# A change to a kernel

A Trainium2 kernel in raw Bass. Each change is traced through the code before it is run; then its result is given, and at the end why.

## The inputs

From the reference program:

~~~python
D_MODEL = 1024
BATCH = 1
SEQ = 512
DEPTH = 1
D_MIX = D_MODEL
CONV_CH = D_MIX // 2
CONV_WIDTH = 31
FOX_HEADS = 8
FOX_HEAD_DIM = 64
FOX_WIDTH = FOX_HEADS * FOX_HEAD_DIM
Q_BLOCK = 128
N_MEM = 256
MEM_HEADS = 4
MEM_HEAD_DIM = 128
MEM_INNER = MEM_HEADS * MEM_HEAD_DIM
D_FF = 4 * D_MODEL
EPS = 1e-6
NEG_INF = -1e30
IN_COLS = 2 * CONV_CH + 3 * FOX_WIDTH + FOX_HEADS
DEPTH_2 = 2
N_MIXERS = 2
N_MLA_LAYERS = (DEPTH_2 + 1) // N_MIXERS
N_HYENA_LAYERS = DEPTH_2 // N_MIXERS
MLA_HEADS = 8
QK_NOPE_DIM = 128
QK_ROPE_DIM = 64
V_HEAD_DIM = 128
Q_LORA_RANK = 384
KV_LORA_RANK = 256
MLA_IN_DIM = Q_LORA_RANK + KV_LORA_RANK + QK_ROPE_DIM
ROPE_THETA = 10000.0
HYENA_ORDER = 2
HYENA_EMB_DIM = 33
HYENA_FILTER_WIDTH = 64
HYENA_FAST_DECAY = 0.3
HYENA_SLOW_DECAY = 1.5
HYENA_TARGET = 1e-2
SHORT_CONV_WIDTH = 3
D_FF_2 = 2816
FFN_CONV_WIDTH = 3
NORM_EPS = 1e-5
RMS_EPS = 1e-6
DEEPNORM_ALPHA = (2.0 * DEPTH_2) ** 0.25
DEEPNORM_BETA = (8.0 * DEPTH_2) ** -0.25
def setup_inputs(seed=0):
    out = dict(first_inputs(seed))
    for name, value in second_inputs(seed + 1).items():
        if name != "x":
            out[name + "_2"] = value
    return out
def setup_inputs(seed=0):
    import zlib
    import numpy as np
    out = dict(_drawn_inputs(seed))
    spreads = {}
    factors = {'mla_g_q_2': 8.0,
     'mla_g_kv_2': 8.0,
     'hy_freq_2': 4.566,
     'hy_d_bias_2': 4.884,
     'ln1_b_2': 2.675}
    for name, (base, spread) in spreads.items():
        noise = np.random.default_rng([zlib.crc32(name.encode()), seed]).standard_normal(out[name].shape)
        drawn = base * np.exp(spread * noise) if base else spread * noise
        out[name] = __import__('jax').numpy.asarray(drawn.astype(out[name].dtype))
    for name, factor in factors.items():
        out[name] = (out[name] * factor).astype(out[name].dtype)
    return out
~~~

## The kernel

This version passes the check below. Parts that the changes do not touch are left out, as marked.

~~~python
from contextlib import ExitStack
import numpy as np
import concourse.bass as bass
from concourse import mybir
F = mybir.dt.float32
R = mybir.dt.float32r
I32 = mybir.dt.int32
ALU = mybir.AluOpType
ACT = mybir.ActivationFunctionType
AX = mybir.AxisListType.X
S = 512
D = 1024
# ... lines 13 to 37 left out
CHUNKS = [
# ... lines 39 to 42 left out
    *[("w_mq", i, 2048) for i in range(2)], *[("w_mo", i, 2048) for i in range(2)],
    *[("w_up", i, 2048) for i in range(16)], *[("w_down", i, 2048) for i in range(16)],
    *[("mla_in", i, 2048) for i in range(3)],
# ... lines 46 to 55 left out
CH = {}
# ... lines 57 to 59 left out
THIRD = {CH["w_mv"][1]: (64, 72), CH["w_mq"][0]: (32, 40), CH["w_up"][1]: (72, 80), CH["mla_in"][1]: (48, 80),
         CH["mla_o"][-1] + 2: (60, 68), CH["hy_o"][-1] + 2: (60, 68), CH["down2_0"][-1] + 2: (76, 84)}
PIECES = {CH["w_mq"][1], CH["w_mo"][0], *THIRD}
# ... lines 63 to 66 left out
    def then_inc(self, sem, n):
        return self
QUIET = Quiet()
class Values:
# ... lines 71 to 79 left out
    def now(self, sem):
        return sem, self.count.get(id(sem), 0)
    def at(self, *name):
        if not self.final:
            return None, 0
        return self.value[name]
# ... lines 86 to 88 left out
    def wait_ge(self, sem, value):
        if self.eng is None or self.passed.get(id(sem), 0) >= value:
            return
        self.eng.wait_ge(sem, value)
        self.passed[id(sem)] = value
# ... lines 94 to 141 left out
        self.n, self.order, self.slot, self.before = n, [], {}, {}
# ... lines 143 to 145 left out
        self.before[name] = self.order[k - self.n] if k >= self.n else None
# ... lines 147 to 195 left out
def build(nc, t):
# ... lines 197 to 202 left out
    with es:
        psum = [es.enter_context(nc.psum_tensor(f"ps{i}", [128, 512], F)) for i in range(8)]
        acc, act_tile, dve_tile, pool_tile = sem("acc"), sem("act_tile"), sem("dve_tile"), sem("pool_tile")
# ... lines 206 to 216 left out
        V = Values()
        up, at, now = V.up, V.at, V.now
# ... lines 219 to 289 left out
        Y1 = sb("Y1", A + 101, [128, 8, 512])
# ... lines 291 to 337 left out
        def bank(*group):
            return psum[bank_of[group]]
# ... lines 340 to 358 left out
        def tensor_program(pe):
# ... lines 360 to 387 left out
            def column_sum(parts, nb=4, first=0):
                for group, ap, need, freed, done in parts:
                    ps = bank(*group) if group in begun else open_bank(*group, hold=True)
                    pe.wait_ge(*at(*need))
                    for b in range(nb):
                        ins = pe.mm(ps[:, b:b + 1], ap[:, blk(first + b)], ONE[:, 0:1], group not in begun and b == 0,
                                    done is not None, shared=True)
                    begun.add(group)
                    if freed and done:
                        ins.then_inc(*up(acc, ("tf", *freed), done))
                    elif freed:
                        ins.then_inc(*up(acc, ("tf", *freed)))
                    elif done:
                        ins.then_inc(*up(acc, done))
                    if done:
                        close(*group)
# ... lines 404 to 531 left out
            column_sum([(("xcol",), DG, ("xacc", 7), None, ("xcol",))])
# ... lines 533 to 626 left out
            for h in range(8):
# ... lines 628 to 632 left out
                if h == 6:
                    column_sum([(("cq2",), CO2[:, 0, :], ("c2acc", 3), None, ("cq2",))])
# ... lines 635 to 639 left out
                if h == 5:
# ... lines 641 to 643 left out
                    column_sum([(("ms",), MSQ[:, 0, :], ("msum", 1), None, ("ms",))], nb=2)
# ... lines 645 to 649 left out
            def post(s, name):
                reserve("yp", s)
                close("yp", s)
                column_sum([(("ys", s), DG, ("yacc", s, 5), None, None),
# ... lines 654 to 661 left out
                for b in range(2):
                    for k in range(4):
                        kk = 4 * c + k
                        ins = pe.mm3(vb[b][:], HMH[kk][:, blk(b)], HML[:, kk, blk(b)], wh[:, 512 * k:512 * k + 512],
                                     wl[:, 512 * k:512 * k + 512], kk == 0, kk == 7)
                    if c == 1:
                        ins.then_inc(*up(acc, ("mv", b), *[("w_used", n)] * b))
                if c == 0:
                    ins.then_inc(*up(acc, ("w_used", n)))
            def mem_q(n):
                w = CH["w_mq"][1]
                wh, wl = chunk(w)
                ps = open_bank("mq", n)
                for k in range(8):
                    col = (2 * k + n % 2) * 128
                    pe.wait_ge(*at("hn", 1, k))
                    ins = pe.mm3(ps[:], wh[:, col:col + 128], wl[:, col:col + 128], *feat(k), k == 0, k == 7)
                ins.then_inc(*up(acc, ("mq", n), *[("w_used", w)] * (n % 2)))
            def mem_s(h):
                for i in range(4):
                    c = 256 * (i % 2)
                    if c == 0:
                        ps = open_bank("ms_", h, i // 2)
                    pe.wait_ge(*at("qm", h))
                    pe.wait_ge(*at("km", h))
                    ins = pe.mm3(ps[:, c:c + 256], QMH[:, h, blk(i)], QML[:, h, blk(i)], KMH[:, h, :], KML[:, h, :],
                                 True, True)
                    if c:
                        ins.then_inc(*up(acc, ("ms_", h, i // 2)))
            def mem_t(h):
                for j in range(2):
                    ps = open_bank("mt", h, j)
                    for i in range(4):
                        pe.wait_ge(*at("mp", h, i))
                        ins = pe.turn(ps[:, blk(i)], PM[h % 2][:, i, blk(j)], IDT[:])
                    ins.then_inc(*up(acc, ("mt", h, j)))
            def mem_pv(h):
                ps = open_bank("mo", h)
                for j in range(2):
                    pe.wait_ge(*at("pm", h, j))
                    pe.wait_ge(*at("vm", j))
                    ins = pe.mm3(ps[:], VMH[:, j, blk(h)], VML[:, j, blk(h)], PMH[h % 2][:, j, :], PML[h % 2][:, j, :],
                                 j == 0, j == 1)
                ins.then_inc(*up(acc, ("mo", h)))
            wh, wl = chunk(CH["w_mq"][0])
            ps = [open_bank("mq", n, hold=True) for n in range(2)]
            for k in range(8):
                for n in range(2):
                    col = (2 * k + n) * 128
                    pe.wait_ge(*at("hn", 1, k))
                    ins = pe.mm3(ps[n][:], wh[:, col:col + 128], wl[:, col:col + 128], *feat(k), k == 0, k == 7)
# ... lines 713 to 732 stand in the diff
            def after_up(n):
                if n == 2:
                    column_sum([(("st", 2), Y2[:, 0, :], ("hacc", 2, 7), None, ("st", 2))])
                if n == 3:
                    spread("rs", 2, slot=4)
            gemm("up", CH["w_up"], 8, 2, feat, lambda k: ("hn", 2, k), after_up)
            def down(group, chunks, after):
                ps = [open_bank(group, m) for m in range(8)]
                def step(m, k, kk, wh, wl):
                    col = kk * 1024 + 128 * m
                    pe.wait_ge(*at(group, "in", k))
                    return pe.mm3(ps[m][:], wh[:, col:col + 128], wl[:, col:col + 128], MRH[k % 5][:], MRL[k % 5][:],
                                  k == 0, k == 2 * len(chunks) - 1)
                for c, n in enumerate(chunks[:-1]):
                    wh, wl = chunk(n)
                    for kk in range(2):
                        k = 2 * c + kk
                        for m in range(8):
                            ins = step(m, k, kk, wh, wl)
                        ins.then_inc(*up(acc, (group, "used", k), *[("w_used", n)] * kk))
                wh, wl = chunk(chunks[-1])
                for m in range(8):
                    for kk in range(2):
                        ins = step(m, 2 * len(chunks) - 2 + kk, kk, wh, wl)
                    ins.then_inc(*up(acc, (group, m), *[("w_used", chunks[-1])] * (m == 7)))
                    if after:
                        after(m)
            down("dn", CH["w_down"], None)
            post(3, "y3")
            def swap(*group, src, need):
                ps = open_bank(*group)
                pe.wait_ge(*at("swap"))
                pe.wait_ge(*at(*need))
                pe.mm(ps[:], SWAP[:], src, True, True).then_inc(*up(acc, group))
            def within_in(n, k):
                if (n, k) == (4, 3):
                    column_sum([(("cqs",), DG, ("cqadd", 1), None, None),
                                (("cqs",), tmp("cq", 2), ("cqsq", 2), ("cq", 2), ("cqs",))])
                if (n, k) == (5, 0):
                    spread("nq", slot=12)
            gemm("mi", CH["mla_in"], 8, 2, feat, lambda k: ("hn", 3, k), within=within_in)
            swap("kx", src=KRS[:], need=("krs",))
            column_sum([(("cvs",), tmp("cq", n), ("cqsq", n), ("cq", n), ("cvs",) if n == 4 else None)
                        for n in (3, 4)])
            def mla_uq(p):
                n = CH["uq"][p]
                wh, wl = chunk(n)
                for m in range(3):
                    ps = open_bank("uq", p, m)
                    for k in range(3):
                        col = (k * 3 + m) * 128
# ... lines 784 to 864 left out
            def mean_sums(d, k, c=None):
                for h in (None,) if d % 2 else (0, 1) if c is None else (c,):
                    ds = ("ds", d, h)
                    column_sum([(ds, X[:, k, :], ("cx", d, k, *piece(c)), None, ds if k == 7 else None)],
                               4 if h is None else 2, 2 * (h or 0))
            def square_sums(d, c, *tiles):
                dq = ("dq", d, c)
                for k in tiles:
                    if k == 5:
                        column_sum([(dq, DG, ("qacc", d, 5), None, None)], 4 if c is None else 2, 2 * (c or 0))
                    else:
                        column_sum([(dq, tmp("dc", d, k), ("dcq", d, k, *piece(c)), None if c == 0 else ("dc", d, k),
# ... lines 877 to 973 left out
        def scalar_program(act):
            done = [0]
            def weights(n):
                while done[0] <= min(n, len(CHUNKS) - 1):
                    i = done[0]
                    done[0] += 1
                    cols, s = CHUNKS[i][2], i % 2
                    act.wait_ge(*at("w_land", i))
                    if i >= 2 and i not in THIRD:
                        act.wait_ge(*at("w_used", i - 2))
                    act.copy(place(i)[0][:, 0:cols], W32[s][:, 0:cols]).then_inc(*up(w_high, ("w_high", i)))
            def out(*names):
                return up(act_tile, *names)
# ... lines 987 to 1093 left out
            act.wait_ge(*now(act_tile))
            act.act(e1, e1, ACT.Exp, -1.0).then_inc(*out())
            act.wait_ge(*now(act_tile))
# ... lines 1097 to 1106 left out
            act.wait_ge(*now(act_tile))
# ... lines 1108 to 1173 left out
            for h in range(8):
# ... lines 1175 to 1185 left out
                if h == 7:
                    for j in range(4):
# ... lines 1188 to 1190 left out
                        act.wait_ge(*now(act_tile))
                        high(HH[:, j, :], CO[:, j, :], ("cat", j))
                    mem_k_high(0)
                    weights(CH["w_out"][0])
                    fox_high(7)
                qk_high(h + 4)
                if h == 4:
                    act.wait_ge(*at("mem"))
                    act.act(MSQ[:], MX[:], ACT.Square, ROOT_D).then_inc(*out(("msq",)))
                if h == 5:
                    for j in range(4):
                        act.wait_ge(*at("xc", j))
                        act.act(CO2[:, j, :], CO[:, j, :], ACT.Square, 512.0 ** -0.5).then_inc(*out(("csq", j)))
                    root(("ms",), 24, "eps6", 2)
                    weights(13)
                if h == 6:
                    for k in range(8):
                        act.wait_ge(*at("mnt", k))
                        act.wait_ge(*at("fo", 6))
                        high(HMH[k], tmp("mn", k)[:, 0:256], ("hm", k))
            mem_k_high(1)
            def y_out(s, name, Y, group, n, *need):
                act.wait_ge(*at(group, n))
                for x in need:
                    act.wait_ge(*at(*x))
                act.copy(Y[:, n, :], bank(group, n)[:]).then_inc(*out(("y", s, n)))
                act.wait_ge(*at("tf", *ring.before[name, n]))
                act.act(tmp(name, n)[:], bank(group, n)[:], ACT.Square, ROOT_D).then_inc(
                    *out(("ysq", s, n), ("free", group, n)))
            def post(s, Y, g2, *need):
                for k in range(8):
                    act.wait_ge(*at("xr", s, k))
                    for x in need:
                        act.wait_ge(*at(*x))
                    if k and g2 is None:
                        high(HH[:, k, :], X[:, k, :], ("hn", s, k))
                    elif k:
                        act.act(HH[:, k, :], X[:, k, :], ACT.Identity, par(g2, k)).then_inc(*out(("hn", s, k, "hi")))
                    if g2 is not None:
                        act.act(Y[:, k, :], X[:, k, :], ACT.Square, ROOT_D).then_inc(*out(("hsq", s, k)))
            roots_next()
            for c, n in enumerate(CH["w_out"]):
                weights(n + 1)
                for m in range(2):
                    y_out(1, "y1", Y1, "wo", 2 * c + m, ("fo", 7))
                    if (c, m) == (3, 0):
                        weights(CH["w_mv"][1])
            root(("ys", 1), 8, "eps6")
            act.wait_ge(*at("wo", 7))
            weights(CH["w_mq"][0])
            post(1, Y1, "g_mem_pre", ("wo", 7))
            act.wait_ge(*at("mv", 1))
            for b in range(2):
# ... lines 1244 to 1251 stand in the diff
                slot = 32 * (h % 2) + 160
                for i in range(4):
                    if h >= 2:
                        act.wait_ge(*at("mt", h - 2, 1))
                    act.wait_ge(*at("max", "ms_", h))
                    act.act(PM[h % 2][:, i, :], bank("ms_", h, i // 2)[:, 256 * (i % 2):256 * (i % 2) + 256], ACT.Exp,
                            SM[:, 20 + i:21 + i], SM[:, slot + i:slot + i + 1], SM[:, slot + 4 + i:slot + 5 + i]).then_inc(
                        *out(("exp", "ms_", h, i), *[("free", "ms_", h, i // 2)] * (i % 2)))
            def mem_norm(h):
                for i in range(2):
                    s, p = 32 * (h % 2) + 168 + i, PM[h % 2][:, i, :]
                    act.wait_ge(*at("rcp", "ms_", h))
                    act.act(p, p, ACT.Identity, SM[:, s:s + 1]).then_inc(*out(("mp", h, i)))
            def mem_turned(h):
                for j in range(2):
                    act.wait_ge(*at("mt", h, j))
                    if h >= 2:
                        act.wait_ge(*at("mo", h - 2))
                    high(PMH[h % 2][:, j, :], bank("mt", h, j)[:], ("pm", h, j))
# ... lines 1271 to 1296 stand in the diff
                weights(n + 1)
                for m in range(4):
                    y_out(2, "y2", Y2, "wm", 4 * c + m, ("mo", 3))
                    if (c, m) == (1, 0):
                        weights(CH["w_up"][1])
            root(("ys", 2), 8, "eps6")
            post(2, Y2, "g_mlp_pre", ("mq", 3))
            def down_high(group, k, *need):
                act.wait_ge(*at(group, "mid", k))
                for x in need:
                    act.wait_ge(*at(*x))
                if k >= 5:
                    act.wait_ge(*at(group, "used", k - 5))
                high(MRH[k % 5][:], MID[:, k, :], (group, "in", k))
            def down(group, chunks, total, evac):
                for c, n in enumerate(chunks[:-1]):
                    if 2 * c + 3 < total:
                        down_high(group, 2 * c + 3)
                    weights(n + 1)
                    if 2 * c + 4 < total:
                        down_high(group, 2 * c + 4)
                weights(chunks[-1] + (2 if chunks[-1] + 2 in THIRD else 1))
                for m in range(8):
                    evac(m)
            for c, n in enumerate(CH["w_up"]):
                weights(n + 1)
                if c == 1:
                    root(("st", 2), 0, "eps6")
                    scale_out(2)
                for k in {13: (0,), 14: (1, 2)}.get(c, ()):
                    down_high("dn", k)
# ... lines 1328 to 1333 stand in the diff
            act.wait_ge(*now(act_tile))
            act.act(CS[:], AN2[:], ACT.Sin, -1.0, par("halfpi")).then_inc(*out(("cosine",)))
            roots_next()
            def q_high(n):
                act.wait_ge(*at("nqt", n))
                high(CQH[:, n, :], tmp("nq", n)[:], ("cqn", n))
            for c, n in enumerate(CH["mla_in"]):
                weights(n + 1)
                for m in (2 * c, 2 * c + 1):
                    i = m - 1
                    act.wait_ge(*at("mi", m))
                    if m:
                        for k in range(8):
                            act.wait_ge(*at("xr", 3, k))
                        act.copy(CQF[:, i, :], bank("mi", m)[:]).then_inc(*out(("cqf", i)))
                        act.wait_ge(*at("tf", *ring.before["cq", i]))
                        act.act(tmp("cq", i)[:], bank("mi", m)[:], ACT.Square, (384.0 if i < 3 else 256.0) ** -0.5).then_inc(
                            *out(("cqsq", i), ("free", "mi", m)))
                    else:
                        act.wait_ge(*at("angle"))
                        act.copy(KRS[:], bank("mi", 0)[:]).then_inc(*out(("krs",)))
                    if m == 3:
                        root(("cqs",), 8, "eps6")
                    if m == 4:
                        q_high(0)
                        q_high(1)
            q_high(2)
            weights(CH["uq"][0])
            root(("cvs",), 16, "eps6")
            act.wait_ge(*at("rkt"))
            high(KRH[:], AN2[:], ("kr",))
            weights(CH["uq"][0] + 1)
            def query(p):
                act.wait_ge(*at("uq", p, 2))
                if p:
                    act.wait_ge(*at("qx", p - 1))
                act.copy(QRS[:], bank("uq", p, 2)[:]).then_inc(*out(("qrs", p)))
            def nope(p):
                weights(CH["uq"][p] + 1)
                for m in range(2):
                    act.wait_ge(*at("uq", p, m))
                    if p:
                        act.wait_ge(*at("ls", 2 * p - 1, 3))
                    else:
                        act.wait_ge(*at("nqt", 2))
                    high(QNH[:, m, :], bank("uq", p, m)[:], ("qn", p, m))
            def rotated(p):
                act.wait_ge(*at("rqt", p))
                for m in range(2):
                    hd = slice(64 * m, 64 * m + 64)
                    high(QR[m][hd, :], tmp("rq", p)[hd, :], ("qr", p, m))
            query(0)
# ... lines 1386 to 1575 left out
        def vector_program(dve):
            taps = [0]
            def out(*names):
                return up(dve_tile, *names)
            def weights(n):
                cols, s = CHUNKS[n][2], n % 2
                h = cols // 2
                dve.wait_ge(*at("w_high", n))
                dve.low(WL[s][:, h:cols], W32[s][:, h:cols], WH[s][:, h:cols]).then_inc(*up(w_low2, ("w_low2", n)))
# ... lines 1585 to 1596 left out
            def reduce_angle(arg, P, *names):
                kq = TMP[4][0:P, :]
                dve.wait_ge(*now(dve_tile))
                dve.ts(kq, arg, 1.0 / TWO_PI, MAGIC, ALU.mult, ALU.add).then_inc(*out())
                dve.wait_ge(*now(dve_tile))
                dve.ts(kq, kq, MAGIC, None, ALU.subtract).then_inc(*out())
                for c in (C1, C2, C3):
                    dve.wait_ge(*now(dve_tile))
                    dve.stt(arg, kq, -c, arg, ALU.mult, ALU.add).then_inc(*out())
                dve.wait_ge(*now(dve_tile))
                dve.ts(arg, arg, PI_IN, -PI_IN, ALU.min, ALU.max).then_inc(*out(*names))
            def layer(l):
                for c in range(2):
                    p = slice(256 * c, 256 * c + 256)
                    arg, kq = bank("mlp", l, c)[0:64, 0:256], TMP[4][0:64, p]
                    dve.wait_ge(*now(dve_tile))
                    dve.wait_ge(*at("mlp", l, c))
                    dve.ts(arg, arg, SM[0:64, 192 + l:193 + l], SM[0:64, 196:197], ALU.add, ALU.mult).then_inc(*out())
                    dve.wait_ge(*now(dve_tile))
                    dve.ts(kq, arg, MAGIC, None, ALU.add).then_inc(*out())
                    dve.wait_ge(*now(dve_tile))
# ... lines 1618 to 1698 left out
            dve.wait_ge(*now(dve_tile))
# ... lines 1700 to 1762 left out
            def maximum(group, nk, scale, slot):
# ... lines 1764 to 1767 left out
                dve.wait_ge(*now(dve_tile))
# ... lines 1769 to 1772 left out
            def fox_max(h):
                s = 32 * (h % 2) + 160
                for i in range(4):
                    dve.wait_ge(*at("fs", h, max(i, 1)))
                    dve.rmax(SM[:, s + i:s + i + 1], logits(h, i)).then_inc(*out())
                    if i:
                        mx = SM[:, s + (0 if i == 1 else i):s + i + 1]
                        dve.wait_ge(*now(dve_tile))
# ... lines 1781 to 1812 left out
                    for j in range(4):
                        low(HL[:, j, :], CO[:, j, :], HH[:, j, :], ("cat", j))
                    mem_k_low(0)
                    weights(CH["w_out"][0])
                fox_low(h)
                qk_out(h + 4)
                if h == 4:
                    convolve(200, 3)
                if h == 5:
                    dve.wait_ge(*at("cmu"))
                    for j in range(4):
                        dve.stt(CO[:, j, :], bank("cmu")[:], -1.0 / 512, CO[:, j, :], ALU.mult, ALU.add).then_inc(
                            *out(("xc", j), *[("free", "cmu")] * (j == 3)))
                    inverse(("ms",), 24, [("col", "mr")], 2)
                if h == 6:
                    dve.wait_ge(*at("crs"))
                    for j in range(4):
                        dve.tt(CO[:, j, :], CO[:, j, :], bank("crs")[:], ALU.mult).then_inc(
                            *out(("xn_", j), *[("free", "crs")] * (j == 3)))
                    dve.wait_ge(*at("mrs"))
                    for k in range(8):
                        vacant("mn", k)
                        dve.stt(tmp("mn", k)[:, 0:256], MX[:, k, :], par("g_memkv", k), RS[:, 0:256], ALU.mult,
                                ALU.mult).then_inc(*out(("mnt", k)))
            mem_k_low(1)
            def post(s, Y, g, g2):
                inverse(("ys", s), 8, [("col", "rps", s)])
                dve.wait_ge(*at("free", *earlier["yp", s]))
                for k in range(10):
                    if k < 8:
                        yn = Y[:, k, :] if k > 1 else bank("yp", s)[:]
                        dve.wait_ge(*at("rps", s))
                        dve.wait_ge(*at("y", s, k))
                        if k == 1:
                            dve.wait_ge(*at("xr", s, 0))
                        dve.stt(yn, Y[:, k, :], par(g, k), bank("rps", s)[:], ALU.mult, ALU.mult).then_inc(
                            *out(("yn", s, k), *[("free", "rps", s)] * (k == 7)))
                    if k < 2:
                        dve.wait_ge(*at("yn", s, k))
                        dve.tt(X[:, k, :], X[:, k, :], yn, ALU.add).then_inc(
                            *out(("xr", s, k), *[("free", "yp", s)] * k))
                    if k == 0:
                        dve.wait_ge(*at("xr", s, 0))
                        if g2 is None:
                            dve.cast(HH[:, 0, :], X[:, 0, :]).then_inc(*out(("hn", s, 0, "hi")))
                        else:
                            dve.ts(HH[:, 0, :], X[:, 0, :], par(g2), None, ALU.mult).then_inc(*out(("hn", s, 0, "hi")))
                    if k == 0 or k > 2:
                        j = max(k - 2, 0)
                        dve.wait_ge(*at("hn", s, j, "hi"))
                        if g2 is None:
                            dve.low(HL[:, j, :], X[:, j, :], HH[:, j, :]).then_inc(*out(("hn", s, j)))
# ... lines 1865 to 1872 stand in the diff
                    dve.tt(Y[:, 0, :], Y[:, 0, :], Y[:, k, :], ALU.add).then_inc(*out(("hacc", s, k)))
# ... lines 1874 to 1890 stand in the diff
                for i in (2, 3):
                    p = PM[h % 2][:, i, :]
                    dve.ts(p, p, SM[:, s + 8 + i:s + 9 + i], None, ALU.mult).then_inc(*out(("mp", h, i)))
            def mem_low(h):
                for j in range(2):
                    low(PML[h % 2][:, j, :], bank("mt", h, j)[:], PMH[h % 2][:, j, :], ("pm", h, j),
                        ("free", "mt", h, j))
            def mem_out(h):
# ... lines 1899 to 1921 stand in the diff
            def down_low(group, k):
                low(MRL[k % 5][:], MID[:, k, :], MRH[k % 5][:], (group, "in", k))
            inverse(("st", 2), 0, [("col", "rs", 2)])
            for n in range(32):
                dve.wait_ge(*at("up", n))
                dve.wait_ge(*at("rscale", 2))
                vacant("up", n)
                tm = tmp("up", n)
                dve.tt(tm[:], bank("up", n)[:], RS[:], ALU.mult).then_inc(*out(("free", "up", n)))
                dve.wait_ge(*now(dve_tile))
                dve.stt(MID[:, n, :], tm[:], 0.0, tm[:], ALU.max, ALU.mult).then_inc(
                    *out(("dn", "mid", n), ("tf", "up", n)))
                if 27 <= n < 30:
                    down_low("dn", n - 27)
            for k in range(3, 32):
                down_low("dn", k)
            post(3, Y3, "g_mlp_post", None)
            dve.wait_ge(*at("pos"))
            dve.cast(ANG[:], POSI[:]).then_inc(*out())
            dve.wait_ge(*now(dve_tile))
            dve.ts(ANG[:], ANG[:], par("inv"), None, ALU.mult).then_inc(*out())
            reduce_angle(ANG[:], 128, ("angle",))
            dve.wait_ge(*at("sine"))
            dve.ts(SN[:], SN[:], par("sgn"), None, ALU.mult).then_inc(*out(("tab",)))
            def normed(name, group, k, src, g, hi, lo, ready, last):
                dve.wait_ge(*at(group))
                vacant(name, k)
                dve.stt(tmp(name, k)[:], src, par(g, k), bank(group)[:], ALU.mult, ALU.mult).then_inc(
                    *out((name + "t", k), *[("free", group)] * last))
                if k:
                    low_part(name, k - 1, ready)
                if last:
                    low_part(name, k, ready)
            def low_part(name, k, ready):
                hi, lo = (CQH, CQL) if name == "nq" else (CVH, CVL)
                low(lo[:, k, :], tmp(name, k)[:], hi[:, k, :], (ready, k), ("tf", name, k))
            dve.wait_ge(*at("cosine"))
            dve.wait_ge(*at("krs"))
            dve.tt(AN2[:], bank("mi", 0)[:], CS[:], ALU.mult).then_inc(*out(("free", "mi", 0)))
            inverse(("cqs",), 8, [("col", "nq")])
            for k in range(3):
                dve.wait_ge(*at("cqf", k))
                normed("nq", "nq", k, CQF[:, k, :], "g_q", CQH[:, k, :], CQL[:, k, :], "cqn", k == 2)
            def rope(plain, copied, swapped, dst, name):
                x = bank(*swapped)[:]
                if plain:
                    dve.wait_ge(*at(*copied))
                    dve.tt(dst, bank(*plain)[:], CS[:], ALU.mult).then_inc(*out(("free", *plain)))
                dve.wait_ge(*at(*swapped))
                dve.tt(x, x, SN[:], ALU.mult).then_inc(*out())
                dve.wait_ge(*now(dve_tile))
                dve.tt(dst, dst, x, ALU.add).then_inc(*out(name, ("free", *swapped)))
# ... lines 1974 to 1998 left out
            def mla_max(h):
                slot = 32 * (h % 2) + 160
                for i in range(4):
# ... lines 2002 to 2004 left out
                    dve.wait_ge(*now(dve_tile))
# ... lines 2006 to 2054 left out
            def moments(d, c):
# ... lines 2056 to 2060 left out
                dve.wait_ge(*now(dve_tile))
                dve.tt(sq, mu, mu, ALU.mult).then_inc(*out())
                dve.wait_ge(*now(dve_tile))
# ... lines 2064 to 2151 left out
            def ffn(l):
                for n in range(44):
# ... lines 2154 to 2159 left out
                    dve.wait_ge(*now(dve_tile))
                    dve.stt(o, q[:, 1:513], par(cw, 3 * j + 1), o, ALU.mult, ALU.add).then_inc(*out())
                    dve.wait_ge(*now(dve_tile))
# ... lines 2163 to 2182 left out
            for n in range(24):
# ... lines 2184 to 2187 left out
                dve.wait_ge(*now(dve_tile))
                dve.stt(y[:], q[:, 1:513], par("w_short", 3 * n + 1), y[:], ALU.mult, ALU.add).then_inc(*out())
                dve.wait_ge(*now(dve_tile))
# ... lines 2191 to 2203 left out
            for o in range(2):
# ... lines 2205 to 2230 left out
                for m in range(8):
# ... lines 2232 to 2240 left out
                    dve.wait_ge(*now(dve_tile))
                    dve.tt(v1, v1, ps[:, 256:512], ALU.add).then_inc(*out())
                    dve.tt(v2, v2, ps[:, 256:512], ALU.subtract).then_inc(*out(("zv", o, m), ("free", "zi", o, m)))
                    if m % 2 == 0:
                        dve.wait_ge(*now(dve_tile))
# ... lines 2246 to 2263 left out
        def pool_program(pool):
            done = [0]
            def weights(n):
                while done[0] <= min(n, len(CHUNKS) - 1):
                    i = done[0]
                    done[0] += 1
                    cols, s = CHUNKS[i][2] // (2 if i in SHARED else 1), i % 2
                    pool.wait_ge(*at("w_high", i))
                    step = 512 if i in PIECES else cols
                    for q in range(0, cols, step):
                        p = slice(q, q + step)
                        ins = pool.low(place(i)[1][:, p], W32[s][:, p], place(i)[0][:, p])
                    ins.then_inc(*up(w_low, ("w_low", i)))
            def out(*names):
                return up(pool_tile, *names)
# ... lines 2279 to 2313 left out
                    if k > 1:
                        pool.wait_ge(*at(*name, k - 1))
                    pool.wait_ge(*at(*need, 0))
                    pool.wait_ge(*at(*need, k))
                    names = [("tf", *freed, i) for i in ((0, 1) if k == 1 else (k,))] if freed else []
                    pool.tt(dst, tile(0) if k == 1 else dst, tile(k), ALU.add).then_inc(*out((*name, k), *names))
            add_up(DG[:], lambda k: tmp("xs", k)[:], 7, ("xsq",), ("xacc",), ("xs",))
            weights(3)
            def gate(j):
                pool.wait_ge(*at("sig", j))
                pool.tt(tmp("sg", j)[:], tmp("sg", j)[:], RS[:], ALU.mult).then_inc(*out(("sgm", j)))
            gate(0)
            weights(4)
            gate(1)
            for k in range(28, 36):
                pool.wait_ge(*at("kd", k))
            pool.wait_ge(*at("f"))
            pool.fill(QA[:].bitcast(F), 1.0).then_inc(*out(("qa",)))
            pool.fill(KA[:].bitcast(F), 1.0).then_inc(*out(("ka",)))
            weights(5)
            gate(2)
            weights(6)
            gate(3)
            weights(12)
            pool.wait_ge(*at("msq"))
            for q in (4, 2, 1):
                pool.tt(MSQ[:, 0:q, :], MSQ[:, 0:q, :], MSQ[:, q:2 * q, :], ALU.add).then_inc(*out(("msum", q)))
                if q > 1:
                    pool.wait_ge(*at("msum", q))
            for j in range(1, 4):
                pool.wait_ge(*at("tap", j, 30))
                if j > 1:
                    pool.wait_ge(*at("cacc", j - 1))
                pool.tt(DG[:], CO[:, 0, :] if j == 1 else DG[:], CO[:, j, :], ALU.add).then_inc(*out(("cacc", j)))
            add_up(CO2[:, 0, :], lambda j: CO2[:, j, :], 3, ("csq",), ("c2acc",))
            weights(13)
            for k in range(8):
                pool.wait_ge(*at("hm", k, "hi"))
                pool.low(HML[:, k, :], tmp("mn", k)[:, 0:256], HMH[k]).then_inc(*out(("hm", k), ("tf", "mn", k)))
            def squares(s, name, start, end):
                add_up(DG[:], lambda n: tmp(name, n)[:], min(end, 5), ("ysq", s), ("yacc", s), (name,), start)
            def post(s, Y):
                for k in range(2, 8):
                    pool.wait_ge(*at("yn", s, k))
                    pool.tt(X[:, k, :], X[:, k, :], Y[:, k, :], ALU.add).then_inc(*out(("xr", s, k)))
            for c, n in enumerate(CH["w_out"]):
                weights(n + 1)
                squares(1, "y1", max(2 * c, 1), 2 * c + 1)
            weights(CH["w_mq"][0])
            post(1, Y1)
            for c, n in enumerate(CH["w_mo"]):
                weights(n + 1)
# ... lines 2366 to 2372 stand in the diff
            weights(CH["mla_in"][1] + 1)
            add_up(DG[:], lambda n: tmp("cq", n)[:], 1, ("cqsq",), ("cqadd",), ("cq",))
            def deep(d, start, end):
                add_up(DG[:], lambda k: tmp("dc", d, k)[:], min(end, 5), ("dcq", d), ("qacc", d), ("dc", d),
                       max(start, 1))
            def deep_norm(d, ahead):
                weights(ahead)
                for c in range(2):
                    p = tokens(c)
                    for k in POOL_LOW:
                        pool.wait_ge(*at("x1", d, k, *piece(c)))
                        pool.low(HL[:, k, p], X[:, k, p], HH[:, k, p]).then_inc(*out(("hn", 4 + d, k, *piece(c))))
            def deep_norm_whole(d, ahead):
                weights(ahead)
                for k in (1, 3, 4, 6):
                    pool.wait_ge(*at("hn", 4 + d, k, "hi"))
                    pool.low(HL[:, k, :], X[:, k, :], HH[:, k, :]).then_inc(*out(("hn", 4 + d, k)))
            def pads(l):
                pool.wait_ge(*at("rstd", 2 * l, 1))
                for q in PADB:
                    pool.fill(q[:, 0:1], 0.0)
                for q in PADB:
                    ins = pool.fill(q[:, 513:514], 0.0)
                ins.then_inc(*out(("pads", l)))
            for n, (start, end) in zip(CH["mla_o"], ((0, -1), (0, 0), (1, 4), (5, 7))):
                weights(n + 1)
                deep(0, start, end)
            deep_norm(0, CH["mla_o"][-1] + 2)
            pads(0)
            weights(CH["down2_0"][-1] + 1)
            deep(1, 0, 7)
            deep_norm_whole(1, CH["down2_0"][-1] + 2)
            pool.wait_ge(*at("rstd", 1, None))
            for q in PADH:
                pool.fill(q[:, 0:1], 0.0)
            for q in PADH:
                ins = pool.fill(q[:, 513:514], 0.0)
            ins.then_inc(*out(("hpads",)))
            def z_turn(o, j, *need):
                a, b, tm = VG[0][:, j, 0:256], VG[0][:, j, 256:512], tmp("zt", o, j)
                pool.wait_ge(*at(*need))
                pool.wait_ge(*at("tf", *ring.before["zt", o, j]))
                pool.tt(tm[:, 0:256], a, b, ALU.add)
                pool.tt(tm[:, 256:512], a, b, ALU.subtract).then_inc(*out(("zs", o, j)))
            for c, n in enumerate(CH["hy_in"]):
                weights(n + 1)
                for i in (2 * c, 2 * c + 1):
                    if 10 <= i < 18:
                        z_turn(0, i - 10, "hyu", i - 10)
            for o in range(2):
                weights(CH["dft_z"][o] + 1)
                for m in range(4):
# ... lines 2425 to 2444 left out
            for n, (start, end) in zip(CH["hy_o"], ((0, -1), (0, 0), (1, 4), (5, 7))):
                weights(n + 1)
                deep(2, start, end)
# ... lines 2448 to 2463 left out
            def weights(*chunks):
                for n in chunks:
                    name, i, cols = CHUNKS[n]
                    if n >= 2:
                        sp.wait_ge(*at("w_high", n - 2))
                        sp.wait_ge(*at("w_low", n - 2))
                        if n - 2 in SHARED:
                            sp.wait_ge(*at("w_low2", n - 2))
                    sp.dma(W32[n % 2][:, 0:cols], t[name][i]).then_inc(*up(w_land[n % 2], ("w_land", n), by=16))
# ... lines 2473 to 2602 left out
def layout(v):
# ... lines 2604 to 2623 left out
    o["w_mq"] = cut(v["w_mq"][0], 8, 2)
    o["w_mo"] = cut(v["w_mo"][0], 4, 4)
    o["w_up"] = cut(v["w_up"][0], 8, 2)
    o["w_down"] = rows(v["w_down"][0], 2)
    mi = v["mla_w_in_2"][0]
    kr = mi[:, 640:704]
    o["mla_in"] = cut(np.concatenate([kr, kr, mi[:, 0:640]], 1), 8, 2)
# ... lines 2631 to 2731 left out
~~~

## The check

Each version is built for the chip and then run in the instruction-level simulator with its race detector on. The run must end, and the outputs must be finite and agree with the reference within bounds. A version can fail by a data race, a semaphore race, a deadlock, NaN or inf, wrong values, a read of memory that it has not written, or a refusal by the build. The simulator fills memory that was never written with NaN and refuses most reads of bytes that still belong to an earlier tile.

## Change 1, to the kernel above

~~~diff
--- before.py
+++ after.py
@@ -713,20 +713,20 @@
             ins.then_inc(*up(acc, ("mq", 0), ("mq", 1), ("w_used", CH["w_mq"][0])))
             for n in range(2):
                 close("mq", n)
-            column_sum([(("st", 1), Y1[:, 0, :], ("hacc", 1, 7), None, ("st", 1))])
             mem_s(0)
             mem_q(2)
             mem_s(1)
+            column_sum([(("st", 1), Y1[:, 0, :], ("hacc", 1, 7), None, ("st", 1))])
+            mem_q(3)
+            mem_s(2)
             mem_t(0)
-            mem_s(2)
-            mem_q(3)
             mem_t(1)
+            mem_s(3)
             mem_pv(0)
-            mem_s(3)
             mem_t(2)
             mem_pv(1)
+            mem_t(3)
             mem_pv(2)
-            mem_t(3)
             mem_pv(3)
             gemm("wm", CH["w_mo"], 4, 4, lambda k: (OMH[:, k, :], OML[:, k, :]), lambda k: ("om", k))
             post(2, "y2")
@@ -1244,8 +1244,6 @@
                 act.wait_ge(*at("mv", b))
                 high(VMH[:, b, :], bank("mv", b)[:], ("vm", b))
             def mq_high(n):
-                if n % 2 == 0:
-                    weights(CH["w_mq"][n // 2] + 1)
                 act.wait_ge(*at("mq", n))
                 high(QMH[:, n, :], bank("mq", n)[:], ("qm", n))
             def mem_exp(h):
@@ -1271,26 +1269,28 @@
             def mem_out(h):
                 act.wait_ge(*at("mo", h))
                 high(OMH[:, h, :], bank("mo", h)[:], ("om", h))
+            weights(CH["w_mq"][1])
             mq_high(0)
             mq_high(1)
+            weights(CH["w_mo"][0])
+            mq_high(2)
             root(("st", 1), 0, "eps6")
             mem_exp(0)
             mem_norm(0)
-            mq_high(2)
             mem_exp(1)
+            mq_high(3)
+            mem_norm(1)
             mem_turned(0)
-            mem_norm(1)
             mem_exp(2)
-            mq_high(3)
+            mem_turned(1)
             mem_norm(2)
-            mem_turned(1)
+            mem_exp(3)
             mem_out(0)
-            mem_exp(3)
             mem_turned(2)
             mem_norm(3)
             mem_out(1)
+            mem_turned(3)
             mem_out(2)
-            mem_turned(3)
             mem_out(3)
             roots_next()
             for c, n in enumerate(CH["w_mo"]):
@@ -1328,6 +1328,7 @@
             down("dn", CH["w_down"], 32, lambda m: y_out(3, "y3", Y3, "dn", m, ("dn", 0)))
             root(("ys", 3), 8, "eps6")
             post(3, Y3, None, ("up", 31))
+            weights(CH["mla_in"][2])
             act.wait_ge(*at("angle"))
             act.act(SN[:], ANG[:], ACT.Sin).then_inc(*out(("sine",)))
             act.act(AN2[:], ANG[:], ACT.Abs).then_inc(*out())
@@ -1865,8 +1866,8 @@
                         else:
                             dve.stt(HL[:, j, :], X[:, j, :], par(g2, j), HH[:, j, :].bitcast(F), ALU.mult,
                                     ALU.subtract).then_inc(*out(("hn", s, j)))
-            def add_squares(s, Y):
-                for k in range(1, 8):
+            def add_squares(s, Y, start=1, end=7):
+                for k in range(start, end + 1):
                     dve.wait_ge(*at("hsq", s, k))
                     if k > 1:
                         dve.wait_ge(*now(dve_tile))
@@ -1874,17 +1875,22 @@
             post(1, Y1, "g_mix_post", "g_mem_pre")
             for b in range(2):
                 low(VML[:, b, :], bank("mv", b)[:], VMH[:, b, :], ("vm", b), ("free", "mv", b))
-            add_squares(1, Y1)
+            add_squares(1, Y1, 1, 2)
             def mq_out(n):
                 low(QML[:, n, :], bank("mq", n)[:], QMH[:, n, :], ("qm", n), ("free", "mq", n))
-            def mem_soft(h):
+            def mem_max(h):
                 s = 32 * (h % 2) + 160
                 for b in range(2):
                     dve.wait_ge(*at("ms_", h, b))
                     dve.rmax(SM[:, s + 2 * b:s + 2 * b + 2],
-                             bank("ms_", h, b)[:].rearrange("p (a c) -> p a c", a=2)).then_inc(*out())
-                dve.wait_ge(*now(dve_tile))
+                             bank("ms_", h, b)[:].rearrange("p (a c) -> p a c", a=2)).then_inc(*out(("mmax", h)))
+            def mem_scale(h):
+                s = 32 * (h % 2) + 160
+                dve.wait_ge(*at("mmax", h))
+                dve.wait_ge(*at("mscale"))
                 dve.tt(SM[:, s:s + 4], SM[:, s:s + 4], SM[:, 24:28], ALU.mult).then_inc(*out(("max", "ms_", h)))
+            def mem_rcp(h):
+                s = 32 * (h % 2) + 160
                 dve.wait_ge(*at("exp", "ms_", h, 3))
                 dve.recip(SM[:, s + 8:s + 12], SM[:, s + 4:s + 8]).then_inc(*out(("rcp", "ms_", h)))
                 dve.wait_ge(*at("rcp", "ms_", h))
@@ -1899,23 +1905,32 @@
                 low(OML[:, h, :], bank("mo", h)[:], OMH[:, h, :], ("om", h), ("free", "mo", h))
             mq_out(0)
             mq_out(1)
+            add_squares(1, Y1, 3, 7)
+            mem_max(0)
+            mq_out(2)
+            mem_max(1)
             inverse(("st", 1), 0, [("rs1",)])
             dve.wait_ge(*at("rs1"))
             dve.ts(SM[:, 24:28], SM[:, 4:8], -MEM_SCALE, None, ALU.mult).then_inc(*out())
             dve.ts(SM[:, 20:24], SM[:, 4:8], MEM_SCALE, None, ALU.mult).then_inc(*out(("mscale",)))
-            mem_soft(0)
-            mq_out(2)
-            mem_soft(1)
+            mem_scale(0)
+            mem_scale(1)
+            mem_rcp(0)
+            mem_rcp(1)
+            mq_out(3)
+            mem_max(2)
+            mem_scale(2)
             mem_low(0)
-            mem_soft(2)
-            mq_out(3)
+            mem_max(3)
+            mem_scale(3)
+            mem_rcp(2)
             mem_low(1)
+            mem_rcp(3)
             mem_out(0)
-            mem_soft(3)
             mem_low(2)
             mem_out(1)
+            mem_low(3)
             mem_out(2)
-            mem_low(3)
             mem_out(3)
             post(2, Y2, "g_mem_post", "g_mlp_pre")
             add_squares(2, Y2)
@@ -2366,7 +2381,7 @@
                 squares(2, "y2", max(4 * c, 1), 4 * c + 3)
             weights(CH["w_mo"][-1] + 2)
             post(2, Y2)
-            weights(CH["w_down"][-1] + 1)
+            weights(CH["w_down"][-1])
             squares(3, "y3", 1, 5)
             weights(CH["w_down"][-1] + 2)
             post(3, Y3)
~~~

### Trace

1. The diff, in order.
 - PE: `st,1` moves after `mem_s(1)`. New order: s0, q2, s1, st1, q3, s2, t0, t1, s3, pv0, t2, pv1, t3, pv2, pv3.
 - ACT: `mq_high` loses its `weights` call, and `weights(w_mq[1])` and `weights(w_mo[0])` stand alone. The exp/norm/turned/out order changes.
 - ACT: new `weights(CH["mla_in"][2])` after `post(3)`.
 - DVE: `add_squares` gains a range. `mem_soft` splits into `mem_max` (new name `mmax`), `mem_scale` and `mem_rcp` on SM columns 160+ and 192+, with a new order.
 - Pool: `weights(w_down[-1] + 1)` becomes `weights(w_down[-1])`.

2. ACT weights. The old `mq_high(0)` called `weights(w_mq[0]+1)`, which is w_mq[1], and `mq_high(2)` called w_mo[0]. The same two chunks now come at or before those points. w_mo[0] waits `w_used` of w_mq[0], posted with `("mq",0),("mq",1)`, and those matmuls need hn 1. Pool makes the lows after `post(1, Y1)`, waiting on `w_high`. No cycle.

3. Split `add_squares`. The first call does k=1,2, the second k=3..7. For k>1 each add waits `now(dve_tile)`, so k=3 sees k=2 complete even after `mq_out(1)`. `hacc 1 7` still exists once. PE waits for it in `column_sum`, now after s1. Does anything before it on PE need DVE work placed after 3..7? s0 needs qm0, q2 needs only `hn` and weights, s1 needs qm1; `mq_out(0)` and `mq_out(1)` precede the adds. Closed. Whether QML overlays Y1[3..7] depends on layout lines left out; the printed `Y1 = sb("Y1", A + 101, ...)` alone does not show it.

4. `mmax`. Both rmax of one h carry `("mmax", h)`. Does the wait cover the second? `Values.up` is left out. `at` returns `self.value[name]`, one pair per name; if the last `up` stands, it is the b=1 rmax. For h=0,1 the wait on `mscale`, counted later on the same `dve_tile`, covers both rmax whatever `up` keeps. For h=2,3 the name must hold the second count. The printed lines show no duplicate check and no first-wins rule. This stays a residual risk.

5. `mem_scale` reads SM[24:28], written by a `ts` counted just before `mscale`; DVE is strict FIFO, so that later count covers it. ACT exp reads SM[20:24] as scale after `("max","ms_",h)`, later still. Good.

6. SM reuse. `mem_max(0)` now precedes rs1. Could ACT still read column 160 from fox head 6? DVE has passed `low` for `qm` 0, which needs ACT's high part of mq0, issued after all fox work. `mem_max(2)` overwrites 160..163 after `mem_rcp(0)` waited `exp ms_ 0 3`, the last reader. `mem_max(3)` follows `mem_rcp(1)` likewise. exp(2) accumulates into 164..167, read by recip(0); exp(2) waits max 2, counted after recip(0). recip(2) writes 168..171 after exp(2,3), which on ACT follows norm(0), and DVE's own scalings of h=0 were counted before max 2. Ordered.

7. PSUM. The bank choice is left out; taking the eight banks in turn, opens are ms00, ms01, mq2, ms10, ms11, st1, mq3, ms20, ms21, mt00, mt01, mt10, mt11, ms30, ms31, mo0, mt20, mt21, mo1, mt30, mt31, mo2, mo3. Each needs the one eight before: ms21 needs ms00 (exp 0,1); mt01 needs mq2 (`mq_out(2)`); mt10 and mt11 need exp 1; ms30 needs st1; ms31 needs mq3 (`mq_out(3)`); mo0 needs ms20 (exp 2); mt21 needs mt00 (`mem_low(0)`); mt30 needs mt10 (`mem_low(1)`); mo2 needs exp 3.

8. Cycle test, first part. ACT: mq_high 0,1,2. mq2 comes from PE before st1, and its lows from pool. root needs st1, which needs hacc, which DVE has finished. DVE: max0 (s0), mq_out2, max1 (s1), inverse, scale0, scale1, rcp0 (exp0), rcp1 (exp1). ACT exp1 needs max 1, and norm0 needs rcp0; scale1 precedes rcp0, so neither blocks. mq_high(3) needs q3, which PE issues right after st1. DVE mq_out3 then max2 need PE s2, whose qm2 is ready. Passes.

9. Middle. ACT norm1 has rcp1. turned0 needs t0: mp 0 is complete. exp2 needs max 2, issued by DVE before `mem_low(0)`, and mt(0,1). DVE low0 needs turned0, earlier on ACT than exp2. DVE max3 needs PE s3, behind t0 and t1, both free of later DVE work. rcp2 needs exp2; norm2 on ACT needs rcp2, which stands after low0, max3 and scale3. All reachable, since turned1 needs only t1.

10. End. exp3 waits max 3 and mt(1,1). out0 needs pv0, with low0 done. turned2 needs t2 (mp 2 from norm2 and rcp2). DVE low1, rcp3 (exp3), out0, low2. pv1 needs low1. norm3 has rcp3. out1, then turned3: t3 sits after pv1 and needs mp 3; it waits mo 1. low3 follows out1. out2 needs pv2 (low2), out3 needs pv3 (low3). No cycle.

11. PM/PMH reuse: exp(2) writes PM[0] after `mt 0 1`, the last reader, since matmuls complete in program order. turned(2) waits `mo 0`, and low(2) follows the high part. PSUM readers: ACT exp waits DVE's max, and DVE low waits ACT's high. No pair of engines meets in a bank.

12. HH reuse: `post(2, ..., ("mq", 3))` still guards it.

13. Pool at the end of w_down. ACT's `weights(chunks[-1] + 2)` needs mla_in[1] landed, for which SP waits `w_low` of w_down[-1]; the new pool call still makes it before squares. SP's wait for mla_in[2] is `w_low` of mla_in[0], now after `squares(3, "y3", 1, 5)`. Those need ysq from evac, which runs before ACT's new call. No cycle.

14. New ACT `weights(mla_in[2])` also waits `w_used` of mla_in[0], posted by PE gemm mi after chunk 0. That needs hn 3 k: ACT's `post(3)` is issued, and DVE and pool posts do not wait for ACT's later work. Banks for mi 0 and 1 follow dn/ys/rps groups, all released by then; the ACT evac of mi is not needed for two banks. `w_low` of mla_in[0] comes from pool before `post(3, Y3)`. Whether SP waits for `sine` or later before this load is left out.

15. Weighing. The semaphores trace through on all engines and every moved read keeps its producer. The riskiest new access is `mem_scale(2)` reading what `mem_max(2)` wrote; `dve.wait_ge(*at("mmax", h))` closes it if the name keeps its last count. Remaining doubts are the unprinted `up`, the Y1 overlay and the SP order. The forecast is a pass.

Verdict before the run: it passes the check (chance of passing: 81 in 100).

### Result

The version passed the check. It also gave the right result on a Trainium2 chip.

## Why change 1 passed

A near version deadlocked:

~~~text
DeadlockException: Deadlock detected!
simulate(): machine quiescent with 17 timeline(s) still parked — deadlock:
  core 0 I-1121: parked on SemWait { wait: SyncWait { sync_type: semaphore, id: 101, ant_name: Some("act_tile"), wait_mode: sem_ge_imm, wait_value: Some(393), wait_reg: None }, receive_overhead_ns: 8 }
  core 0 I-2463: parked on SemWait { wait: SyncWait { sync_type: semaphore, id: 107, ant_name: Some("w_land0"), wait_mode: sem_ge_imm, wait_value: Some(240), wait_reg: None }, receive_overhead_ns: 4 }
[cut]
~~~

From that version to this one:

~~~diff
--- before.py
+++ after.py
@@ -2382,4 +2382,5 @@
             weights(CH["w_mo"][-1] + 2)
             post(2, Y2)
+            weights(CH["w_down"][-1])
             squares(3, "y3", 1, 5)
             weights(CH["w_down"][-1] + 2)
~~~

The most fragile line is Pool's `weights(CH["w_down"][-1])`, standing before `squares(3, "y3", 1, 5)`. Pool's `weights` is cumulative, so this one call makes every `w_low` from after `w_up[1]` (the reach of `weights(CH["w_mo"][-1] + 2)`) through the last `w_down` chunk. SP loads chunk n only after `sp.wait_ge(*at("w_low", n - 2))`.

The near version lacks that line. Pool goes from `post(2, Y2)` to `squares`, which waits for `ysq` of stage 3, made by ACT only after down matmuls that use the last `w_down` chunk. No low exists for `w_up[2]`, so SP cannot load `w_up[4]`, ACT cannot copy it, and the matmuls that `ysq` needs cannot run.

The message fits: `w_land0` at 240 is 240/16 = 15 loads into slot 0, chunk 28. That is likely `w_up[4]`, since `w_up` begins at 24 if so; the chunk list is partly unprinted. The `act_tile` wait for 393 is likely Pool waiting for a `ysq`; the message does not name its engine.

The change shortens the call from `w_down[-1] + 1` to `w_down[-1]`. That suffices: `mla_in[1]`, which ACT needs before the evacuation, waits for `w_low` of `w_down[-1]`. The deciding rule is in the code's waits.

The trace in hindsight. The forecast was right. Step 13 decided it for the line that matters: "the new pool call still makes it before squares". It followed only the end of `w_down`, though; the same call also carries the lows from `w_up[2]` onward, which is where the near version likely stopped. Recounted: in step 7, `ms21` is the ninth open and pairs with `ms00`, and `mt30` the twentieth pairs with `mt10`. Step 7 rests on a guess about bank choice, step 4 on the unprinted `up`, step 3 on the unprinted layout and step 14 on the unprinted SP order. The result settles these doubts for this version: no failure came from `mmax`, the overlay or the load order.

To carry over. When a call to a cumulative weight-preparation helper is moved or shortened, list every chunk that it alone prepares, and check that the engine reaches it before any wait whose producer needs those chunks.
